# A change to a kernel

A Trainium2 kernel in raw Bass. Each change is traced through the code before it is run; then its result is given, and at the end why.

## The inputs

From the reference program:

~~~python
D_MODEL = 1024
BATCH = 1
SEQ = 256
DEPTH = 2
D_FF = 2816
FFN_RES_SCALE = 0.5
RMS_EPS = 1e-6
PLE_DIM = 256
QBLK = 128
A_HEADS = 8
A_KV_HEADS = 2
A_GROUP = A_HEADS // A_KV_HEADS
A_HEAD_DIM = 64
WINDOW = 128
B_HEADS = 8
B_Q_LORA = 256
B_KV_LORA = 128
B_NOPE_DIM = 64
B_ROPE_DIM = 32
B_V_DIM = 64
ROPE_THETA = 10000.0
C_HEADS = 16
C_HEAD_DIM = 64
FORGET_BIAS_CENTER = 3.0
N_EVEN = (DEPTH + 1) // 2
N_ODD = DEPTH // 2
EVEN_IN_SPLITS = (A_HEADS * A_HEAD_DIM, A_KV_HEADS * A_HEAD_DIM, A_KV_HEADS * A_HEAD_DIM, B_Q_LORA, B_KV_LORA, B_ROPE_DIM)
EVEN_IN_DIM = A_HEADS * A_HEAD_DIM + 2 * A_KV_HEADS * A_HEAD_DIM + B_Q_LORA + B_KV_LORA + B_ROPE_DIM
EVEN_MIX_DIM = A_HEADS * A_HEAD_DIM + B_HEADS * B_V_DIM
ODD_MIX_DIM = C_HEADS * C_HEAD_DIM
ODD_IN_DIM = 3 * ODD_MIX_DIM + C_HEADS
DEPTH_2 = 1
N_MEM = 256
EPS = 1e-6
NEG = -1e30
MOBA_HEADS = 8
MOBA_HD = 64
MOBA_WIDTH = MOBA_HEADS * MOBA_HD
MOBA_BLOCK = 256
MOBA_TOPK = 3
Q_CHUNK = 128
GMLP_GROUPS = 8
def setup_inputs(seed=0):
    out = dict(first_inputs(seed))
    for name, value in second_inputs(seed + 1).items():
        if name != "x":
            out[name + "_2"] = value
    return out
def setup_inputs(seed=0):
    import zlib
    import numpy as np
    out = dict(_drawn_inputs(seed))
    spreads = {}
    factors = {'ple_norm': 2.811,
     'ev_sinks': 3.7,
     'ev_cq_norm': 4.412,
     'ev_ckv_norm': 3.123,
     'norm_mix_g_2': 4.866,
     'gmlp_norm_g_2': 8.0,
     'norm_xa_g_2': 8.0,
     'norm_mem_g_2': 8.0,
     'norm_ffn_g_2': 30.88,
     'final_g_2': 31.968}
    for name, (base, spread) in spreads.items():
        noise = np.random.default_rng([zlib.crc32(name.encode()), seed]).standard_normal(out[name].shape)
        drawn = base * np.exp(spread * noise) if base else spread * noise
        out[name] = __import__('jax').numpy.asarray(drawn.astype(out[name].dtype))
    for name, factor in factors.items():
        out[name] = (out[name] * factor).astype(out[name].dtype)
    return out
~~~

## The kernel

This version passes the check below. Parts that the changes do not touch are left out, as marked.

~~~python
from contextlib import ExitStack
import concourse.bass as bass
from concourse import mybir
import numpy as np
F32 = mybir.dt.float32
F32R = mybir.dt.float32r
U32 = mybir.dt.uint32
BF16 = mybir.dt.bfloat16
F16 = mybir.dt.float16
ACT = mybir.ActivationFunctionType
ALU = mybir.AluOpType
AX = mybir.AxisListType.X
# ... lines 13 to 34 left out
LEAD = 2
# ... lines 36 to 110 left out
def build(nc, a, stop=None):
    with ExitStack() as ctx:
# ... lines 113 to 116 left out
        pe_done, act_done = Signal(sem("pe_done")), Signal(sem("act_done"))
        dve_done, pool_done = Signal(sem("dve_done")), Signal(sem("pool_done"))
# ... lines 119 to 144 left out
        with nc.sbuf_tensor("rounded", [P, 14336], F32R) as rounded:
            pass
        arena = sb("arena", [17408])
# ... lines 148 to 190 left out
        g0, m0 = first["gmlp"], first["xkv"]
        stored[g0:g0 + 2], stored[m0:m0 + 2] = [m0, m0 + 1], [g0, g0 + 1]
# ... lines 193 to 205 left out
        def split_hi(act, u):
            if u < N_UNITS and u not in plain:
                act.wait_ge(unit_loaded[u % RING], 16 * (u // RING + 1))
                if u >= RING:
                    act.wait_ge(*pe_done["used", u - RING])
                act.activation(w_hi[:, u % RING, :, :], raw[:, u % RING, :, :], ACT.Copy).then_inc(*act_done.mark("w_hi", u))
# ... lines 212 to 707 left out
        def tensor_turn(pe, key, src, rows, i, m, b, free=()):
# ... lines 709 to 714 left out
            last.then_inc(*pe_done.mark("turn", key, i))
        def turned_out(e, by, key, i, places, b, scale):
            e.wait_ge(*pe_done["turn", key, i])
# ... lines 718 to 1321 left out
            dve.tensor_scalar(nz, z, -1.0, None, ALU.mult).then_inc(*dve_done.mark("forget", "minus"))
            dve.wait_ge(*dve_done["forget", "minus"])
            dve.tensor_tensor(nz, z, nz, ALU.min).then_inc(*dve_done.mark("forget", "below"))
            dve.wait_ge(*dve_done["forget", "below"])
            dve.tensor_scalar(z, z, 0.0, None, ALU.min).then_inc(*dve_done.mark("forget", "low"))
            dve.wait_ge(*dve_done["forget", "low"])
            dve.wait_ge(*act_done["forget", "ln"])
            dve.tensor_tensor(lf, z, lf, ALU.subtract).then_inc(*dve_done.mark("forget", "logf"))
            split_lo(dve, o0 + 3 + LEAD)
            out_c(dve, 1, 1)
            dve.wait_ge(*pe_done["forget", 2])
            sums = shaped(bank[0][:, 0:NT * HEADS_C], NT, HEADS_C, 1)
            dve.tensor_scalar(q_in[:, :, :, DC + 1:], sums, 1.0 / SC, None, ALU.mult).then_inc(*dve_done.mark("forget", "q"))
            dve.tensor_scalar(k_in[:, :, :, DC:DC + 1], sums, -1.0, None, ALU.mult).then_inc(*dve_done.mark("forget", "k"))
            split_lo(dve, o0 + 4 + LEAD)
            split_lo(dve, o0 + 5 + LEAD)
            out_c(dve, 1, 2)
            for j in range(1, 8, 2):
                _, name, i, b, scale, dst = turn_c(0, j)
                turned_out(dve, 1, name, i, whole(dst, i, 2, WC), b, scale)
            for s in range(N_CHAIN):
                att_c[1].vector_step(dve, s - 8)
                att_c[0].vector_step(dve, s)
                if s < 6:
                    split_lo(dve, o0 + 6 + s + LEAD)
                    if s % 2:
                        out_c(dve, 1, 3 + s // 2)
                if 6 <= s < 10:
                    _, name, i, _, scale, dst = turn_c(1, s - 2)
                    turned_out(dve, 1, name, i, whole(dst, i, 2, WC), 7, scale)
                if s == N_CHAIN - 2:
                    split_lo(dve, first["od_out"] + LEAD)
            vector_project_to_h(dve, "mix1", first["od_out"], KC, hand, begun=True, ahead=1)
        def vector_project_to_h(dve, stage, u0, chunks, hand, begun=False, ahead=0):
            per = chunks // UB
            for i in range(ahead, per):
                split_lo(dve, u0 + i + LEAD)
            vector_to_h(dve, stage, 0, begun)
            for i in range(per - 1):
                split_lo(dve, u0 + per + i + LEAD)
            hand()
            vector_to_h(dve, stage, 1)
            split_lo(dve, u0 + 2 * per - 1 + LEAD)
        def pool_odd(pool):
            pool.wait_ge(*dve_done["o_lo", "B", 7])
            pool.dma_start(f_raw, a["w_f"]).then_inc(wf_loaded, 16)
            pool.dma_start(bf, a["b_f"].partition_broadcast(P)).then_inc(bf_loaded, 16)
            pool.memset(q_in[:, :, :, DC:DC + 1], 1.0 / SC)
            pool.memset(k_in[:, :, :, DC + 1:], 1.0).then_inc(*pool_done.mark("cleared", "odd"))
        qk, values_m, gates = view(0, NT, 2 * HEADS_M, DM), view(2048, NT, HEADS_M, DM), view(4096, NT, 2 * D)
        uv = view(8192, NT, 2 * G_W)
        qt_m, kt_m = (shaped(rounded[:, at:at + HEADS_M * T], HEADS_M, T) for at in (10240, 12288))
        k_low_m = shaped(rounded[:, 0:HEADS_M * T], HEADS_M, T)
        ex_m = view(14336, 3, BLK)
        wm, g_row, between_row = shaped(one_j, G_GRP, P), one_i[:, D:D + G_W], one_i[:, 0:D]
        flat_qk = qk.rearrange("p t h d -> p t (h d)")
        memory = view(10240, NT, D)
        kn, vn = view(0, NT, 512), view(1024, NT, 512)
        att_m = Attention("M", HEADS_M, up_to, lambda hd, n: qt_m[:, hd, n * P:(n + 1) * P], lambda hd: kt_m[:, hd, :],
                          lambda hd, t: values_m[:, t, hd, :], a_at(), None, ex_m, diagonal=True, more=view(3072, 2, BLK), paired=6,
                          k_low=lambda hd: k_low_m[:, hd, :])
        PAIRS_M = ((4, 5), (6, 7), (4, 5), (6, 7), (6, 7), (4, 5), (6, 7), (6, 7), (6, 7))
        def turn_m(j):
            i = 2 * (j % 2)
            if j < 2:
                return (lambda t, x: flat_qk[:, t, x * P:(x + 1) * P]), "qm", i
            return (lambda t, x: flat_qk[:, t, 512 + x * P:512 + (x + 1) * P]), "km", i
        def half_rows(half):
            return slice(half * 64, (half + 1) * 64)
        def heads_m(j, half):
            return slice(4 * (j % 2) + half, 4 * (j % 2) + 4, 2)
        def turned_m(j, half):
            return bank[j][half_rows(half), :].rearrange("p (x t) -> p x t", x=2)
        def scalar_turned_m(act, j):
            _, name, i = turn_m(j)
            act.wait_ge(*pe_done["turn", name, i])
            for half in range(2):
                dst = (qt_m, kt_m)[j // 2][half_rows(half), heads_m(j, half), :]
                last = act.activation(dst, turned_m(j, half), ACT.Copy, scale=1.0 if j // 2 else DM ** -0.5)
            last.then_inc(*act_done.mark("turned_hi", j))
# ... lines 1402 to 1408 stand in the diff
                    last = dve.tensor_tensor(k_low_m[half_rows(half), heads, :], turned_m(j, half),
                                             f32(kt_m[half_rows(half), heads, :]), ALU.subtract)
                else:
                    last = dve.scalar_tensor_tensor(qt_m[half_rows(1 - half), heads, :], turned_m(j, half), DM ** -0.5,
                                                    f32(qt_m[half_rows(half), heads, :]), ALU.mult, ALU.subtract)
            last.then_inc(*dve_done.mark("turned_lo", j))
        def pool_turned_m(pool, j):
            for dst, made in ((kt_m, act_done["turned_hi", j]), (k_low_m, dve_done["turned_lo", j])):
                pool.wait_ge(*made)
                for half in range(2):
                    last = pool.tensor_copy(dst[half_rows(1 - half), heads_m(j, half), :],
                                            f32(dst[half_rows(half), heads_m(j, half), :]))
            last.then_inc(*pool_done.mark("twice", j))
        def v_at(t):
            return uv[:, t, 512:1024]
        def mem_chunk(t, k):
            return memory[:, t, k * P:(k + 1) * P]
        def uv_chunk(t, k):
            return uv[:, t, k * P:(k + 1) * P]
        def gates_chunk(t, k):
            return gates[:, t, k * P:(k + 1) * P]
        MIX2_BANKS = (6, 7, 0, 1)
        def mix2(k):
            return gain("mix2", k)
        def tensor_moba_lift(pe, prev, part):
            wait_h(pe, prev, part)
            for i in (2 * part, 2 * part + 1):
                tensor_lift(pe, "mix2", h_chunk, 2 * i, KC, MIX2_BANKS[i])
        def scalar_moba_lift(act, part):
            if part == 0:
                act.wait_ge(*dve_done["both_gains"])
            for i in (2 * part, 2 * part + 1):
                scalar_lift(act, "mix2", 2 * i, KC, MIX2_BANKS[i], mix2, x_hi)
        def vector_moba_lift(dve, part):
            if part == 0:
                at_mix, at_first = GAINS["mix2"][0], GAINS["final"][0]
                dve.tensor_tensor(gains[:, at_mix:at_mix + KC], gains[:, at_mix:at_mix + KC], gains[:, at_first:at_first + KC],
                                  ALU.mult).then_inc(*dve_done.mark("both_gains"))
                dve.wait_ge(*dve_done["both_gains"])
            for i in (2 * part, 2 * part + 1):
                vector_lift(dve, "mix2", 2 * i, KC, MIX2_BANKS[i], mix2, x_hi, x_lo)
        MB_BANKS = ((0, 1), (4, 5))
        def spatial(b):
            both = bank[6 + b].rearrange("p (t c) -> p t c", t=NT)
            for g in range(4 * b, 4 * b + 4):
                yield g, both[:, :, g % 4 * 64:(g % 4 + 1) * 64], uv[:, :, 512 + g * 64:576 + g * 64]
        def tensor_moba(pe, prev, hand):
            m0, mo, gm, kv, o2 = (first[n] for n in ("in2", "moba", "gmlp", "xkv", "out2"))
            def unit(i):
                n, k0, u = i // 2, 4 * (i % 2), m0 + crossed(i)
                take(pe, u)
                if n >= 2 and not k0:
                    pe.wait_ge(*act_done["m", (0, 1, 3, 2, 4, 6, 7)[n - 2]])
                    if n in (2, 3, 5):
                        pe.wait_ge(*dve_done["m", (0, 1, 3, 2)[n - 2]])
                tensor_unit(pe, u, x_at(), KC, range(k0, k0 + 4), PAIRS_M[n], BLK,
                            ready=(lambda k: begin_lift(pe, "mix2", k)) if n == 0 else None,
                            between=(lambda: tensor_moba_lift(pe, prev, 1)) if i == 0 else None, name=("m", n) if k0 else None)
# ... lines 1467 to 1473 stand in the diff
            for signal, name in ((act_done, ("m", 2)), (dve_done, ("m", 2)), (dve_done, ("turned_lo", 0)), (dve_done, ("turned_lo", 2)),
                                 (pool_done, ("twice", 2))):
                pe.wait_ge(*signal[name])
            for s in range(9):
                if s == 1:
                    pe.wait_ge(*dve_done["turned_lo", 1])
                if s == 2:
                    pe.wait_ge(*dve_done["turned_lo", 3])
                    pe.wait_ge(*pool_done["twice", 3])
                if s == 5:
                    pe.wait_ge(*act_done["m", 5])
                att_m.tensor_step(pe, s)
                unit(9 + s)
            att_m.tensor_weights(pe, 7)
            att_m.tensor_values(pe, 4)
            att_m.tensor_values(pe, 5)
            def out_part(n, t, cs=range(UB)):
                for c in cs:
                    pe.wait_ge(*dve_done["o_lo", "M", UB * t + c])
                    last = product(pe, bank[MB_BANKS[n][t]][:, :], (mo + n) % RING, c, BLK, a_hi[:, c, t * P:(t + 1) * P],
                                   a_lo[:, c, t * P:(t + 1) * P], c == 0, c == UB - 1)
                if cs[-1] == UB - 1:
                    last.then_inc(*pe_done.mark("block", "ma", n, t))
            take(pe, mo)
            out_part(0, 0)
            att_m.tensor_values(pe, 6)
            att_m.tensor_values(pe, 7)
            out_part(0, 1, range(0, 2))
            take(pe, mo + 1)
            pe.wait_ge(*dve_done["o_lo", "M", 6])
            out_part(1, 0)
            out_part(0, 1, range(2, 4))
            pe_done.also("used", mo)
            out_part(1, 1)
            pe_done.also("used", mo + 1)
            pe.wait_ge(*act_done["m", 8])
            pe.wait_ge(*dve_done["v_normed", 1])
            for b in range(2):
                for g, psum, place in spatial(b):
                    last = pe.matmul(psum, wm[:, g, :], place, start=True, stop=True)
                last.then_inc(*pe_done.mark("spatial", b))
            pe.wait_ge(mem_loaded, 16)
            for i in range(4):
                if i >= 2:
                    pe.wait_ge(*act_done["z", i - 2])
                tensor_lift(pe, "mem", mem_chunk, 2 * i, KC, (2, 3, 6, 7)[i])
            def lift_uz():
                for i in range(2):
                    pe.wait_ge(*dve_done["uz", 1])
                    tensor_lift(pe, "uz", uv_chunk, 2 * i, 4, (6, 7)[i])
            def memory_half(n, u, meanwhile=None):
                for i in range(2):
                    take(pe, u + i)
                    tensor_unit(pe, u + i, x_at(), KC, range(4 * i, 4 * i + 4), ((4, 5), (0, 1))[n], BLK,
                                ready=(lambda k: begin_lift(pe, "mem", k)) if n == 0 else None, name=("mem", n) if i else None)
                    if i == 0 and meanwhile:
                        meanwhile()
            pe.wait_ge(*dve_done["weighed", "ma", 1])
            memory_half(0, gm, lift_uz)
            for n in range(2):
                take(pe, kv + n)
                if n == 1:
                    pe.wait_ge(*act_done["kv_mem", 0])
                    pe.wait_ge(*dve_done["kv_mem", 0])
                tensor_unit(pe, kv + n, a_at(), 4, range(4), MB_BANKS[n], BLK,
                            ready=(lambda k: begin_lift(pe, "uz", k)) if n == 0 else None, name=("mb", n))
            def lift_gates(part):
                pe.wait_ge(*dve_done["weighed", "mb", part])
                for i in (0, 1):
                    tensor_lift(pe, "gates", gates_chunk, 4 * part + 2 * i, KC, (6, 7, 2, 3)[2 * part + i])
            pe.wait_ge(*dve_done["weighed", "mb", 0])
            memory_half(1, kv + 2, lambda: lift_gates(0))
            for n in range(2):
                for i in range(2):
                    u = o2 + 2 * n + i
                    if n and i:
                        hand()
                    take(pe, u)
                    if i == 0 and n == 0:
                        pe.wait_ge(*dve_done["weighed", "mb", 1])
                    elif i == 0:
                        pe.wait_ge(*act_done["kv_mem", 1])
                        pe.wait_ge(*dve_done["kv_mem", 1])
                    tensor_unit(pe, u, x_at(), KC, range(4 * i, 4 * i + 4), ((4, 5), (0, 1))[n], BLK,
                                ready=(lambda k: begin_lift(pe, "gates", k)) if n == 0 else None,
                                between=(lambda: lift_gates(1)) if n == 0 and i == 0 else None,
                                name=("out2", n) if i else None)
        def out_m(e, t, n):
            e.wait_ge(*pe_done["block", "m", n, t])
            psum = bank[PAIRS_M[n][t]][:, :]
            if n < 2:
                last = scale_out(e, t, psum, flat_qk[:, t, n * BLK:(n + 1) * BLK])
            elif n == 2:
                last = values_out(e, t, psum, values_m[:, t, :, :])
            elif n < 5:
                last = e.activation(uv[:, t, (n - 3) * BLK:(n - 2) * BLK], psum, ACT.Gelu_apprx_tanh, scale=rstd(t))
            else:
                last = e.activation(gates[:, t, (n - 5) * BLK:(n - 4) * BLK], psum, ACT.Sigmoid, scale=rstd(t))
            return last
        def scalar_moba(act, prev, hand):
            m0, mo, gm, kv, o2 = (first[n] for n in ("in2", "moba", "gmlp", "xkv", "out2"))
            split_hi(act, m0 + LEAD)
            scalar_moba_lift(act, 1)
            wait_h(act, prev, 1)
            scalar_squares(act, "final1", h_tile, D, 40)
            split_hi(act, m0 + 1 + LEAD)
            act.wait_ge(*dve_done["h_normed"])
            scalar_squares(act, "mix2", h_tile, D, 0)
            split_hi(act, m0 + 2 + LEAD)
            act.wait_ge(*dve_done["rstd_both"])
            out_m(act, 0, 0).then_inc(*act_done.mark("m", 0))
            split_hi(act, m0 + 3 + LEAD)
            out_m(act, 0, 1).then_inc(*act_done.mark("m", 1))
            split_hi(act, m0 + 4 + LEAD)
            split_hi(act, m0 + 5 + LEAD)
            out_m(act, 0, 2).then_inc(*act_done.mark("m", 2))
            split_hi(act, m0 + 6 + LEAD)
            split_hi(act, m0 + 7 + LEAD)
# ... lines 1592 to 1606 stand in the diff
                        last.then_inc(*act_done.mark("m", 4 + s // 2))
            act.wait_ge(*act_done["m", 8])
            scalar_squares(act, "v", v_at, G_W, 24)
            split_hi(act, mo + LEAD)
            split_hi(act, mo + 1 + LEAD)
            for b in range(2):
                act.wait_ge(*pe_done["spatial", b])
                for g, psum, place in spatial(b):
                    last = act.activation(place, psum, ACT.Identity, bias=gains[:, GAINS["bs"][0] + g:GAINS["bs"][0] + g + 1])
                last.then_inc(*act_done.mark("z", b))
            for i in range(4):
                scalar_lift(act, "mem", 2 * i, KC, (2, 3, 6, 7)[i], lambda k: gain("mem", k), x_hi)
            act.wait_ge(*act_done["square", "v", 1])
            scalar_squares(act, "mem", lambda t: memory[:, t, :], D, 32)
            split_hi(act, gm + LEAD)
            for i in range(2):
                scalar_lift(act, "uz", 2 * i, 4, (6, 7)[i], None, a_hi)
            split_hi(act, gm + 1 + LEAD)
            act.wait_ge(*pool_done["rstd", "mem"])
            out_mem(act, 0, 0)
            for i in range(3):
                split_hi(act, kv + i + LEAD)
            for i in (0, 1):
                scalar_lift(act, "gates", 2 * i, KC, (6, 7)[i], None, x_hi)
            split_hi(act, kv + 3 + LEAD)
            out_mem(act, 0, 1)
            split_hi(act, o2 + LEAD)
            for i in (2, 3):
                scalar_lift(act, "gates", 2 * i, KC, (2, 3)[i - 2], None, x_hi)
            for i in (1, 2):
                split_hi(act, o2 + i + LEAD)
            hand()
            split_hi(act, o2 + 3 + LEAD)
        def out_mem(e, t, n):
            e.wait_ge(*pe_done["block", "mem", n, t])
            scale_out(e, t, bank[((4, 5), (0, 1))[n][t]][:, :], (kn, vn)[n][:, t, :],
                      32).then_inc(*(act_done, dve_done)[t].mark("kv_mem", n))
        def vector_moba(dve, hand):
            m0, mo, gm, kv, o2 = (first[n] for n in ("in2", "moba", "gmlp", "xkv", "out2"))
            split_lo(dve, m0 + LEAD)
            vector_moba_lift(dve, 1)
            vector_mean(dve, "final1", D, 40)
            dve.wait_ge(*pool_done["rstd", "final1"])
            dve.wait_ge(between_loaded, 16)
            for t in range(NT):
                dve.scalar_tensor_tensor(h[:, t, :], h[:, t, :], rstd(t, 40), between_row, ALU.mult,
                                         ALU.mult).then_inc(*dve_done.mark("h_normed"))
            split_lo(dve, m0 + 1 + LEAD)
            vector_mean(dve, "mix2", D, 0)
            dve.wait_ge(*pool_done["rstd", "mix2"])
            dve.tensor_tensor(small[:, 4:6], small[:, 4:6], small[:, 44:46], ALU.mult).then_inc(*dve_done.mark("rstd_both"))
            split_lo(dve, m0 + 2 + LEAD)
            dve.wait_ge(*dve_done["rstd_both"])
            out_m(dve, 1, 0).then_inc(*dve_done.mark("m", 0))
            split_lo(dve, m0 + 3 + LEAD)
            out_m(dve, 1, 1).then_inc(*dve_done.mark("m", 1))
            split_lo(dve, m0 + 4 + LEAD)
            dve.wait_ge(*act_done["m", 1])
            dve.wait_ge(*dve_done["m", 1])
            rotate(dve, "m", qk[:, :, :, 0:32], qk[:, :, :, 32:64], *trig("trig_m", DM // 2, 2 * HEADS_M),
                   shaped(arena[:, 13312:14336], NT, 16, 32), shaped(arena[:, 14336:15360], NT, 16, 32))
            split_lo(dve, m0 + 5 + LEAD)
# ... lines 1669 to 1681 stand in the diff
            dve.tensor_tensor(wm, wm, const("tri").unsqueeze(1).broadcast_to([P, G_GRP, P]),
                              ALU.mult).then_inc(*dve_done.mark("masked"))
            vector_mean(dve, "v", G_W, 24)
            dve.wait_ge(*pool_done["rstd", "v"])
            dve.wait_ge(gmlp_g_loaded, 16)
            for t in range(NT):
                dve.scalar_tensor_tensor(v_at(t), v_at(t), rstd(t, 24), g_row, ALU.mult,
                                         ALU.mult).then_inc(*dve_done.mark("v_normed", t))
            def weigh(key, first_col, n):
                for t in range(NT):
                    place = gates[:, t, first_col + n * BLK:first_col + (n + 1) * BLK]
                    dve.wait_ge(*pe_done["block", key, n, t])
                    dve.tensor_tensor(place, bank[MB_BANKS[n][t]][:, :], place,
                                      ALU.mult).then_inc(*dve_done.mark("weighed", key, n))
                    if first_col:
                        into = gates[:, t, n * BLK:(n + 1) * BLK]
                        dve.wait_ge(*dve_done["weighed", key, n])
                        dve.tensor_tensor(into, into, place, ALU.add).then_inc(*dve_done.mark("weighed", key, n))
            dve.wait_ge(*act_done["m", 8])
            for n in range(2):
                split_lo(dve, mo + n + LEAD)
                weigh("ma", 0, n)
            for i in range(4):
                vector_lift(dve, "mem", 2 * i, KC, (2, 3, 6, 7)[i], lambda k: gain("mem", k), x_hi, x_lo)
            for t in range(NT):
                dve.wait_ge(*act_done["z", 1])
                dve.tensor_tensor(uv[:, t, 0:512], uv[:, t, 0:512], v_at(t), ALU.mult).then_inc(*dve_done.mark("uz", t))
            vector_mean(dve, "mem", D, 32)
            split_lo(dve, gm + LEAD)
            for i in range(2):
                vector_lift(dve, "uz", 2 * i, 4, (6, 7)[i], None, a_hi, a_lo)
            split_lo(dve, gm + 1 + LEAD)
            dve.wait_ge(*pool_done["rstd", "mem"])
            out_mem(dve, 1, 0)
            for n in range(2):
                split_lo(dve, kv + n + LEAD)
                weigh("mb", D, n)
            split_lo(dve, kv + 2 + LEAD)
            for i in (0, 1):
                vector_lift(dve, "gates", 2 * i, KC, (6, 7)[i], None, x_hi, x_lo)
            split_lo(dve, kv + 3 + LEAD)
            out_mem(dve, 1, 1)
            split_lo(dve, o2 + LEAD)
            for i in (2, 3):
                vector_lift(dve, "gates", 2 * i, KC, (2, 3)[i - 2], None, x_hi, x_lo)
            split_lo(dve, o2 + 1 + LEAD)
            vector_to_h(dve, "out2", 0)
            split_lo(dve, o2 + 2 + LEAD)
            hand()
            vector_to_h(dve, "out2", 1)
            split_lo(dve, o2 + 3 + LEAD)
        def pool_moba(pool):
            pool.wait_ge(*dve_done["o_lo", "C1", 7])
            pool.dma_start(wm, a["gmlp_w"]).then_inc(gmlp_w_loaded, 16)
            pool.dma_start(g_row, a["gmlp_g"].partition_broadcast(P)).then_inc(gmlp_g_loaded, 16)
            pool.dma_start(between_row, a["final_norm"].partition_broadcast(P)).then_inc(between_loaded, 16)
            pool_root(pool, "final1", 40)
            pool_root(pool, "mix2", 0)
            for j in (2, 3):
                pool_turned_m(pool, j)
            pool.wait_ge(*dve_done["o_lo", "M", 7])
            pool.dma_start(memory, a["mem"].rearrange("(t p) d -> p t d", p=P)).then_inc(mem_loaded, 16)
            pool_root(pool, "v", 24)
            pool_root(pool, "mem", 32)
        kt_x, qn_x, qt_x = view(2048, HEADS_X, T), view(4096, NT, 512), view(5120, HEADS_X, T)
        att_x = Attention("X", HEADS_X, lambda n: [0, 1], lambda hd, n: qt_x[:, hd, n * P:(n + 1) * P], lambda hd: kt_x[:, hd, :],
                          lambda hd, t: vn[:, t, hd * DX:(hd + 1) * DX], a_at(), None, view(7168, 3, BLK), wide=True)
        XA_BANKS = (2, 3, 6, 7)
        def tensor_cross_start(pe, prev):
            tensor_normed(pe, "xa", prev, 0, XA_BANKS)
            for i in (0, 2):
                tensor_turn(pe, "kx", lambda t, x: kn[:, t, x * P:(x + 1) * P], P, i, 2, 6 + i // 2)
        def turn_queries(pe, t):
            pe.wait_ge(*act_done["xq", t])
            for x in range(HEADS_X):
                last = transpose_to(pe, bank[6 + t][:, x * P:(x + 1) * P], qn_x[:, t, x * P:(x + 1) * P])
            last.then_inc(*pe_done.mark("turn", "qx", t))
        def queries_turned(t):
            return qt_x[:, :, t * P:(t + 1) * P], bank[6 + t][:, :].rearrange("p (h q) -> p h q", q=P)
        def tensor_cross(pe, prev, hand):
# ... lines 1762 to 1818 left out
        def scalar_cross(act, prev, hand):
# ... lines 1820 to 1830 left out
            act.wait_ge(*pe_done["turn", "qx", 1])
# ... lines 1832 to 1847 left out
        def vector_cross(dve, hand):
            q0, xo = first["xq"], first["xo"]
            vector_normed(dve, "xa", 1, "xa", XA_BANKS)
            dve.wait_ge(*pe_done["turn", "qx", 0])
# ... lines 1852 to 2633 left out
~~~

## The check

Each version is built for the chip and then run in the instruction-level simulator with its race detector on. The run must end, and the outputs must be finite and agree with the reference within bounds. A version can fail by a data race, a semaphore race, a deadlock, NaN or inf, wrong values, a read of memory that it has not written, or a refusal by the build. The simulator fills memory that was never written with NaN and refuses most reads of bytes that still belong to an earlier tile.

## Change 1, to the kernel above

~~~diff
--- before.py
+++ after.py
@@ -1402,7 +1402,7 @@
         def vector_turned_m(dve, j):
             dve.wait_ge(*act_done["turned_hi", j])
             if j // 2:
-                dve.wait_ge(*pe_done["turn", "km", 2])
+                dve.wait_ge(*pe_done["turn", "qm", 2])
             for half in range(2):
                 heads = heads_m(j, half)
                 if j // 2:
@@ -1467,7 +1467,7 @@
             for i in (0, 2, 1, 3, 4, 5, 6, 7):
                 unit(i)
             pe.wait_ge(*dve_done["rotated", "m"])
-            for j in (0, 2, 1, 3):
+            for j in (2, 0, 3, 1):
                 src, name, i = turn_m(j)
                 tensor_turn(pe, name, src, P, i, 2, j)
             unit(8)
@@ -1592,15 +1592,16 @@
             for t in range(NT):
                 last = out_m(act, t, 3)
             last.then_inc(*act_done.mark("m", 3))
-            for j in (0, 2):
+            for j in (2, 0):
                 scalar_turned_m(act, j)
             split_hi(act, m0 + 8 + LEAD)
-            for j in (1, 3):
+            for j in (3, 1):
                 scalar_turned_m(act, j)
             for s in range(att_m.n_steps):
+                if s < 9:
+                    split_hi(act, m0 + 9 + s + LEAD)
                 att_m.scalar_step(act, s)
                 if s < 9:
-                    split_hi(act, m0 + 9 + s + LEAD)
                     if s % 2 == 0:
                         for t in range(NT):
                             last = out_m(act, t, 4 + s // 2)
@@ -1669,13 +1670,14 @@
             out_m(dve, 1, 2).then_inc(*dve_done.mark("m", 2))
             split_lo(dve, m0 + 6 + LEAD)
             split_lo(dve, m0 + 7 + LEAD)
-            for j in (0, 2):
+            for j in (2, 0):
                 vector_turned_m(dve, j)
             split_lo(dve, m0 + 8 + LEAD)
-            for j in (1, 3):
-                vector_turned_m(dve, j)
             for s in range(att_m.n_steps):
                 att_m.vector_step(dve, s)
+                if s == 0:
+                    for j in (1, 3):
+                        vector_turned_m(dve, j)
                 if s < 9:
                     split_lo(dve, m0 + 9 + s + LEAD)
             dve.wait_ge(gmlp_w_loaded, 16)
~~~

### Trace

1. The diff, hunk by hunk.
- `vector_turned_m`: for j of 2 or 3, the wait moves from `pe_done["turn", "km", 2]` to `pe_done["turn", "qm", 2]`. It stands before the writes to `k_low_m`.
- `tensor_moba`: the four turns run j = 2, 0, 3, 1 instead of 0, 2, 1, 3 (banks 0 to 3, source `flat_qk`).
- `scalar_moba`: `scalar_turned_m` runs 2, 0, then 3, 1. In the step loop, `split_hi(act, m0 + 9 + s + LEAD)` moves ahead of `att_m.scalar_step(act, s)`.
- `vector_moba`: `vector_turned_m` runs 2, 0. The pair 1, 3 moves into the loop, after `att_m.vector_step(dve, 0)` and before that trip's `split_lo`.

2. What does the altered wait protect? `rounded` is allocated in a `with` whose body is `pass`, so it is released at once, and `arena` follows. The layout reads as one region under two names. `k_low_m` is `rounded[:, 0:2048]` and `qk` is `view(0, NT, 16, 64)`, also 2048 columns from 0, so writing `k_low_m` destroys `qk`. Every transpose that reads `flat_qk` must finish first.

3. Is `("qm", 2)` the last turn now? `turn_m` gives j=2: ("km", 0); j=0: ("qm", 0); j=3: ("km", 2); j=1: ("qm", 2). The PE order 2, 0, 3, 1 ends with j=1. The Trainium skill's TensorE page states that matmuls start and complete in program order, and a transpose is a matmul in transpose mode. The increment is on the turn instruction itself, `last.then_inc(*pe_done.mark("turn", key, i))`. Reaching it therefore proves all four turns done. The old name would now leave j=1 unread; the new name covers it. Closed.

4. Can DVE, waiting at j=2 for the last turn, block that turn? Before the turns PE runs units 0 to 7 and waits `dve_done["rotated", "m"]`. DVE has issued `rotate` and `split_lo` up to m0+7+LEAD by then. The visible PE code between the first and last turn has no wait on `turned_lo`. The lines inside `tensor_turn` are left out, but the call passes no `free`. Closed on the printed lines.

5. Do the ACT and DVE orders agree? ACT marks `turned_hi` in the order 2, 0, 3, 1. DVE asks 2, 0, later 1, 3. By the time DVE asks for 1, ACT needs only its own earlier turns and `split_hi(m0 + 8 + LEAD)`; asking 1 before 3 merely waits for the later count. Each DVE read of bank j follows `act_done["turned_hi", j]`, so ACT and DVE do not read one bank together. Operands are unchanged in kind: PSUM tensor in, one SBUF tensor in.

6. Does the deferral of j=1, 3 let PE overwrite banks 1 and 3 too early? PE before s=0 waits `turned_lo` 0 and 2 and `twice` 2, but not 1 or 3. At s=1 it waits `turned_lo` 1; at s=2 `turned_lo` 3 and `twice` 3. Before the change DVE also marked 0 and 2 ahead of 1 and 3, so PE was already free to run step 0 and unit 9 while banks 1 and 3 were unread. Unit 9 has n=4 and writes `PAIRS_M[4]`, banks 6 and 7. Step 1 was likewise allowed before `turned_lo` 3. DVE still marks 1 before 3, so each wait guards the same accesses. Step 0's data, through j=0 and j=2, is complete at the same gate. Closed.

7. Does step 1 or 2 lose any ordering on ACT's `turned_hi`? `turned_lo` 1 now implies `turned_hi` 1, which is ACT's last, hence `turned_hi` 3 as well. That is stronger than before. Pool waits by name for `turned_hi` 3 and `turned_lo` 3 before `twice` 3. Closed.

8. Does the deferral deadlock? DVE now needs `vector_step(0)` to finish before `turned_lo` 1, which PE needs to enter step 1. PE step 0 needs `turned_lo` 0 and 2, both marked before the loop, plus Pool's `twice` 2, which needs only `turned_hi` 2 and `turned_lo` 2. ACT's `scalar_step(0)` follows `split_hi(m0 + 11)`. The body of `vector_step` is left out. A cycle arises only if step 0 on DVE or ACT consumes something from PE step 1; the printed gates, with s=1 needing turn 1 and s=2 needing turn 3, suit a pipeline where step s serves scores of step s. Nothing printed shows a cycle.

9. Does the earlier `split_hi` deadlock? It waits for `unit_loaded` and `pe_done["used", u - RING]`, with u = m0+11+s. `RING` is left out; a lead of 2 calls for at least 3 slots, so the unit waited for is at most m0+8+s.
- s=0: unit 8 runs before PE step 0. It needs `act_done["m", 3]`, marked before ACT's turns, and weights split already.
- s=4: unit 12 runs in PE trip 3. It needs `act_done["m", 4]`, marked at ACT s=0.
- s=8: unit 16 runs in PE trip 7. It needs `act_done["m", 7]`, marked at ACT s=6.
PE trip s-1 can ask at most for ACT work of steps already issued. For the raw slot, DVE's split of m0+8+s belongs to its trip s-3. Closed for any ring of three or more.

10. Does the moved split disturb `out_m`? At s=4 ACT waits for block ("m", 6), units 12 and 13; unit 13 follows PE step 4, and its weights were split at trip 2. The mark order `m` 4 to 8 is unchanged. Semaphore targets come by name through `mark`, so reordering marks shifts both sides together.

11. Do writes of `vector_step(0)` collide with pending turns? The turned data live in `rounded` 0 to 2048 and 10240 to 14336. `ex_m` starts at 14336, `more` at 3072, and `values_m` occupies 2048 to 3072. None overlaps.

12. Weighing. The riskiest new access is DVE's write of `k_low_m` over `qk` under the new wait; the PE order ending at j=1 = ("qm", 2) closes it. The remaining doubt is the unprinted body of `vector_step(0)` ahead of `turned_lo` 1, where a dependence on PE step 1 would hang. The printed lines point to a pass.

Verdict before the run: it passes the check (chance of passing: 83 in 100).

### Result

The version passed the check. It also gave the right result on a Trainium2 chip.

## Why change 1 passed

A near version failed with a data race:

~~~text
RaceCondition: Single-core race (core 0)
WRITE(rounded) without proper synchronization with prior op READ(arena) which is PE instruction #4845, but this WRITE is only synchronized with PE instructions through #4844.
Prior Instruction I-5831 :  PE Matmult out=[dt.float32@banks_set+512:[[4096, 128], [1, 128]]] in=[dt.float32@consts_sb_set:[[1362, 128], [1, 128]], dt.float32@arena_set+256:[[17408, 128], [1, 128]]] start_tensor_calc=True stop_tensor_calc=True is_transpose=True tile_size=(128, 128) tile_position=(0, 0) 
[cut]
~~~

From that version to this one:

~~~diff
--- before.py
+++ after.py
@@ -1403,5 +1403,5 @@
             dve.wait_ge(*act_done["turned_hi", j])
             if j // 2:
-                dve.wait_ge(*pe_done["turn", "km", 2])
+                dve.wait_ge(*pe_done["turn", "qm", 2])
             for half in range(2):
                 heads = heads_m(j, half)
~~~

The easiest place to break is DVE's first pair of writes of `k_low_m`, in `vector_turned_m(dve, 2)`. `k_low_m` is `rounded[:, 0:HEADS_M * T]` and `qk` is `view(0, NT, 2 * HEADS_M, DM)`; the message's pairing of a WRITE of `rounded` with a READ of `arena` shows that the two share bytes. The pair at j = 2 covers heads 0 to 3, columns 0 to 1023 of `qk`, from which each of the four turns reads, so transposes of all four turns must be complete before it.

PE now runs the turns as `for j in (2, 0, 3, 1)`. By `turn_m`, j = 1 is ("qm", 2), so `dve.wait_ge(*pe_done["turn", "qm", 2])` waits for the last of the four. The Trainium skill's TensorE page says matmuls complete in program order, so the other three are done too.

The near version waits on ("km", 2), which is j = 3, the third turn. Its message fits: PE #4845 is a transpose into `banks_set+512`, bank 1, from `arena_set+256`, which is column block x = 2, the start of turn j = 1. The DVE write was ordered only through #4844. The message cuts off before naming the write; `k_low_m` at j = 2 is the likely one. In the kernel before the change, j = 3 came last, so the old name was right there. The deciding rule, a wait covering the last reader of the overwritten bytes, comes from the code and the message.

The trace in hindsight. The forecast was right. Steps 2 and 3 decided it: the overlap of `k_low_m` with `qk`, and ("qm", 2) as the last turn in the new order. Step 4 leaned on the unprinted body of `tensor_turn`, step 8 on the guess that PE step s serves step s on the other engines, step 9 on the unprinted `RING` and `crossed`, and step 6 on the unprinted score banks. The pass settles the hang doubt of steps 8 and 12 and shows no race from the deferred pair.

To carry over. When producers on one in-order engine are reordered, check that each wait standing for "all of them are done" names the one that is now issued last, above all where the waiter then overwrites the producers' source under another tensor name.
